# A change to a kernel

A Trainium2 kernel in raw Bass. Each change is traced through the code before it is run; then its result is given, and at the end why.

## The inputs

From the reference program:

~~~python
D_MODEL = 1024
BATCH = 1
SEQ = 2048
DEPTH = 1
MLA_HEADS = 4
QK_NOPE_DIM = 128
QK_ROPE_DIM = 64
QK_DIM = QK_NOPE_DIM + QK_ROPE_DIM
V_HEAD_DIM = 128
Q_LORA_RANK = 512
KV_LORA_RANK = 256
MLA_WIDTH = MLA_HEADS * V_HEAD_DIM
ROPE_THETA = 10000.0
Q_BLOCK = 128
POOL_WINDOWS = (2, 4, 8, 16)
POOL_GROUPS = len(POOL_WINDOWS)
POOL_WIDTH = D_MODEL - MLA_WIDTH
POOL_GROUP_DIM = POOL_WIDTH // POOL_GROUPS
MIX_WIDTH = MLA_WIDTH + POOL_WIDTH
IN_SPLITS = (Q_LORA_RANK, KV_LORA_RANK, QK_ROPE_DIM, MLA_WIDTH, POOL_WIDTH, POOL_WIDTH)
IN_WIDTH = sum(IN_SPLITS)
RMS_EPS = 1e-6
LN_EPS = 1e-5
N_META = 16
MIX_WIDTH_2 = D_MODEL
ATTN_WIDTH = MIX_WIDTH_2 // 2
HGRN_WIDTH = MIX_WIDTH_2 - ATTN_WIDTH
ATTN_HEADS = 8
ATTN_HEAD_DIM = ATTN_WIDTH // ATTN_HEADS
KV_RANK = 128
IDX_HEADS = 4
IDX_DIM = 64
TOPK_MAX = 256
HGRN_EXPAND = 128
HGRN_HEADS = HGRN_WIDTH // HGRN_EXPAND
HGRN_CHUNK = 64
REL_BUCKETS = 32
REL_MAX_DIST = 128
DN_ALPHA = (2 * DEPTH) ** 0.25
EPS = 1e-6
def setup_inputs(seed=0):
    out = dict(first_inputs(seed))
    for name, value in second_inputs(seed + 1).items():
        if name != "x":
            out[name + "_2"] = value
    return out
def setup_inputs(seed=0):
    import zlib
    import numpy as np
    out = dict(_drawn_inputs(seed))
    spreads = {}
    factors = {'q_norm_g': 8.0,
     'w_uq': 3.011,
     'kv_norm_g': 8.0,
     'pool_scale': 3.042,
     'ln_b': 2.718,
     'meta_tokens_2': 7.056,
     'rel_bias_2': 8.0,
     'kv_norm_g_2': 8.0,
     'hgrn_norm_g_2': 2.89,
     'ln_b_2': 2.676}
    for name, (base, spread) in spreads.items():
        noise = np.random.default_rng([zlib.crc32(name.encode()), seed]).standard_normal(out[name].shape)
        drawn = base * np.exp(spread * noise) if base else spread * noise
        out[name] = __import__('jax').numpy.asarray(drawn.astype(out[name].dtype))
    for name, factor in factors.items():
        out[name] = (out[name] * factor).astype(out[name].dtype)
    return out
~~~

## The kernel

This version passes the check below. Parts that the changes do not touch are left out, as marked.

~~~python
import concourse.bass as bass
import numpy as np
from concourse import mybir
from contextlib import ExitStack
D = 1024
S = 2048
P = 128
KC = D // P
TB = 512
G = S // TB
NB = S // P
BG = TB // P
# ... lines 13 to 19 left out
HALO = 16
META = 16
H2, DH2 = 8, 64
HI = 4
# ... lines 24 to 29 left out
HUGE = 3e38
# ... lines 31 to 33 left out
VEC = {}
# ... lines 35 to 38 left out
    VEC[_name] = _at
# ... lines 40 to 72 left out
def second_steps(g):
    first = BG * g
# ... lines 75 to 77 left out
    for pair in range(2):
# ... lines 79 to 84 left out
        for lev in range(len(LEVELS) + 1):
# ... lines 86 to 109 left out
def keys_of(i):
    return (i + 1) * P
# ... lines 112 to 214 left out
def program(nc, A, out_t):
    f32, bf16, i32 = mybir.dt.float32, mybir.dt.bfloat16, mybir.dt.int32
    ALU, ACT, AX = mybir.AluOpType, mybir.ActivationFunctionType, mybir.AxisListType
    u8, u16 = mybir.dt.uint8, mybir.dt.uint16
    x1_t = nc.dram_tensor("x1_t", (P, KC, S), f32, kind="Internal").ap()
# ... lines 220 to 222 left out
    ctx = ExitStack()
    with ctx:
        def sem(name):
            return ctx.enter_context(nc.semaphore(name))
        def alloc(stack, name, shape, dt=f32):
            return stack.enter_context(nc.sbuf_tensor(name, shape, dt))
        ring = [alloc(ctx, f"weights{i}", [P, KC * P]) for i in range(SLOTS)]
        ident = alloc(ctx, "ident", [P, P])
# ... lines 231 to 238 stand in the diff
        std = alloc(ctx, "std", [P, TB])
        rstd = alloc(ctx, "rstd", [P, TB])
        tmp = alloc(ctx, "tmp", [P, 2, TB])
        o_sb = alloc(ctx, "o_sb", [P, TB])
        stat = alloc(ctx, "stat", [P, 64])
# ... lines 244 to 269 left out
        ql = alloc(two, "ql", [P, H2, TB])
# ... lines 271 to 289 left out
        w_wi = alloc(two, "w_wi", [P, KC, HI])
# ... lines 291 to 295 left out
        two.close()
# ... lines 297 to 312 stand in the diff
        o_acc = [ctx.enter_context(nc.psum_tensor(f"o_acc{i}", [P, TB], f32)) for i in range(2)]
        tile_ready = sem("tile_ready")
        drained = [sem(f"drained{i}") for i in range(RING)]
# ... lines 316 to 322 stand in the diff
        dve_step = sem("dve_step")
# ... lines 324 to 338 left out
        squared = sem("squared")
        scaled = sem("scaled")
        x_out = sem("x_out")
        stored = sem("stored")
# ... lines 343 to 355 left out
        h_free = sem("h_free")
        o_squared = sem("o_squared")
        u_meta = sem("u_meta")
# ... lines 359 to 373 left out
        stored2 = sem("stored2")
        block = ctx.enter_context(nc.Block())
        def counter(semaphore):
            count = [0]
            def step(eng, ins):
                count[0] += 1
# ... lines 380 to 385 stand in the diff
            n = T[name]
            eng.wait_ge(drained[n % RING], n // RING + 1)
        def bank(*name):
            return banks[T[name] % RING]
        def drains(ins, *name):
            ins.then_inc(drained[T[name] % RING], 1)
        def sq_view(buf):
            return buf[:].rearrange("p (k t) -> p k t", k=KC)
        POOL_STEPS = 4 + (0 + 1 + 2 + 3) + 4
# ... lines 395 to 400 stand in the diff
                                              in1=bank(tag + "out", g, c)[:], op0=ALU.mult, op1=ALU.add), tag + "out", g, c)
            wait_tile(dve, tag + "mean", g)
            drains(V.tensor_scalar(rstd[:], bank(tag + "mean", g)[:], -1.0 / D, None, ALU.mult), tag + "mean", g)
            wait_drained(dve, tag + "mean", g)
            V.tensor_tensor(x_t[:], x_t[:], rstd[:].unsqueeze(1).broadcast_to([P, KC, TB]), ALU.add).then_inc(centred, 1)
            wait_drained(dve, tag + "var", g)
            dve.wait_ge(centred, g + 1 + (0 if tag == "1" else G))
# ... lines 408 to 412 left out
            V.tensor_tensor(x_t[:], x_t[:], rstd[:].unsqueeze(1).broadcast_to([P, KC, TB]), ALU.mult).then_inc(scaled, 1)
# ... lines 414 to 435 left out
        def halved(ap, w):
            return ap.rearrange("p e (n t) -> p (e n) t", t=2 * w)
        @block.sync
        def _(sp):
            for dst, src in ((ident[:], A["ident"]), (vec[:], A["vec"]), (pool_w[:], A["pool_w"]),
                             (pool_cnt[:], A["pool_cnt"]), (pos_qi[:], A["pos_q"]),
                             (pos_i, A["pos_k"].broadcast_to([P, S])), (w_ukv, A["w_ukv"])):
# ... lines 443 to 460 stand in the diff
                    for dst, src in SECOND_CONSTANTS:
# ... lines 462 to 468 stand in the diff
                    load_x(name[1], x1_t)
                if sent >= SLOTS:
                    wait_tile(sp, *STREAM[sent - SLOTS][3])
# ... lines 472 to 483 stand in the diff
            step = counter(pool_step)
# ... lines 485 to 490 left out
            for g in range(G):
                for j in range(4):
                    wait_drained(pool, "u", g, j)
                    step(pool, pool.tensor_copy(u_in[:, j, 0:HALO], halo[:, j, :]))
                    src = u_in[:, j, :]
                    for s in range(j + 1):
# ... lines 497 to 501 left out
                        dst = u_sum[:, s % 2, :]
# ... lines 503 to 505 left out
                        src = dst
# ... lines 507 to 510 left out
            pool.wait_ge(win_summed, 4 * G)
# ... lines 512 to 515 left out
            pool.wait_ge(t5_here, 16)
# ... lines 517 to 522 stand in the diff
                        n = level_no(g, pair, k)
                        if k >= 2:
                            pool.wait_ge(lev_made, n - 1)
                        b, e = halved(hb, w), halved(he[k % 2], w)
# ... lines 527 to 544 left out
        def _(act):
# ... lines 546 to 551 left out
            def latents(tag, g, n, sq, gain, before):
                for j in range(n):
                    wait_tile(act, tag, g, j)
                    step(act, A_(sq[:, j, :], bank(tag, g, j)[:], ACT.Square))
                    if j == 0 and before is not None:
                        wait_tile(act, *before)
                    drains(A_(lat[:, j, :], bank(tag, g, j)[:], ACT.Copy, scale=vec[:, gain + j:gain + j + 1]), tag, g, j)
            def root(name, width, e, free=None):
# ... lines 560 to 562 left out
                drains(A_(std[:], bank(*name)[:], ACT.Sqrt, scale=1.0 / width, bias=eps[:, e:e + 1]), *name)
            act.wait_ge(const_here, 16 * 7)
            act.wait_ge(const_made, 5)
            for g in range(G):
# ... lines 567 to 573 stand in the diff
                    drains(A_(val[:, BG * g + b, :], bank("v", g, b)[:], ACT.Copy), "v", g, b)
# ... lines 575 to 582 stand in the diff
                    drains(A_(q_nope[:, h, :], bank("q_nope", g, h)[:], ACT.Copy), "q_nope", g, h)
                for j in range(4):
                    wait_tile(act, "gate_a", g, j)
                    drains(A_(gate[:, j, :], bank("gate_a", g, j)[:], ACT.Silu), "gate_a", g, j)
                for j in range(4):
                    wait_tile(act, "u", g, j)
                    if g == 0 and j == 0:
                        act.wait_ge(q_rotated, 1)
# ... lines 591 to 597 stand in the diff
                        i, h = units[u - 1]
                        for c in range(S // TB):
                            m = (H1 * BG * g + u - 1) * (S // TB) + c
                            wait_tile(act, "prob_t", i, h, c)
                            if m >= PT_SLOTS:
                                act.wait_ge(pv_done, m - PT_SLOTS + 1)
                            drains(A_(prob_t[:, m % PT_SLOTS, :], bank("prob_t", i, h, c)[:], ACT.Copy), "prob_t", i, h, c)
                    if u < len(units):
                        n = H1 * BG * g + u
                        act.wait_ge(row_max, n + 1)
                        p = probs[:, (n % 2) * S:(n % 2 + 1) * S]
                        A_(p, p, ACT.Exp, scale=QK_DIM ** -0.5, bias=stat[:, 8 + n % 2:9 + n % 2],
# ... lines 610 to 624 stand in the diff
            drains(A_(c_t[:, 0:META], bank("m_c")[:, 0:META], ACT.Copy, scale=vec[:, VEC["kv_g2"]:VEC["kv_g2"] + 1]), "m_c")
            wait_tile(act, "m_c_sq")
            drains(A_(std[:, 0:META], bank("m_c_sq")[:, 0:META], ACT.Sqrt, scale=1.0 / P, bias=eps[:, 0:1]), "m_c_sq")
            act.wait_ge(lb_arg, 1)
            A_(lb[:, 0, :], lb[:, 0, :], ACT.Exp).then_inc(lb_exp, 1)
            for h in range(H3):
                wait_tile(act, "m_f", h)
                drains(A_(probs[:, h * META:(h + 1) * META], bank("m_f", h)[:, 0:META], ACT.Sigmoid), "m_f", h)
            act.wait_ge(f_made, 1)
            A_(probs[:, 0:H3 * META], probs[:, 0:H3 * META], ACT.Ln).then_inc(f_log, 1)
            wait_tile(act, "m_i")
            drains(A_(h_i[0:META, 0, :], bank("m_i")[0:META, :], ACT.Copy), "m_i")
            act.wait_ge(lev_diff_meta, 1)
            A_(probs[:, 256:256 + H3 * META], probs[:, 256:256 + H3 * META], ACT.Exp).then_inc(u_meta, 1)
            wait_tile(act, "m_k_t")
            drains(A_(kd_t[0:META, 0, :], bank("m_k_t")[0:META, :], ACT.Copy), "m_k_t")
            def relus(i, c):
                wide_ = index_chunks(i)[c][1]
                for h in range(HI):
# ... lines 644 to 647 left out
                    drains(A_(tmp[:, m % 2, 0:wide_], bank("index", i, c, h)[:, 0:wide_], ACT.Relu,
                              scale=DH2 ** -0.5), "index", i, c, h)
            def counts_of(i, h, slot):
                for r in rounds_at(i, h, slot):
                    keys = slice(keys_of(i + 1) - keys_by_act(i + 1), keys_of(i + 1))
                    act.wait_ge(mid_made, rounds_before(i + 1) + r + 1)
# ... lines 654 to 659 stand in the diff
                        h = st[2]
# ... lines 661 to 664 left out
                        elif h == 0:
                            act.wait_ge(u_meta, 2)
                        wait_tile(act, *st)
                        drains(A_(hf[:, h % 2, :], bank(*st)[:], ACT.Sigmoid), *st)
                    elif kind == "hq":
# ... lines 670 to 673 left out
                        drains(A_(hqb[:, h % 2, :], bank(*st)[:], ACT.Silu), *st)
                        if h % 2 == 1:
# ... lines 676 to 683 stand in the diff
                    elif kind == "i":
                        for b in range(BG):
                            wait_tile(act, "i", g, b)
                            drains(A_(h_i[:, b, :], bank("i", g, b)[:], ACT.Copy), "i", g, b)
# ... lines 688 to 691 left out
                    elif kind == "c":
                        wait_tile(act, *st)
                        step(act, A_(tmp[:, 0, :], bank(*st)[:], ACT.Square))
                        drains(A_(c_t[:, g * TB:(g + 1) * TB], bank(*st)[:], ACT.Copy, scale=vec[:, VEC["kv_g2"]:VEC["kv_g2"] + 1]), *st)
# ... lines 696 to 708 left out
                    elif kind == "level":
                        pair, lev = st[2], st[3]
# ... lines 711 to 713 left out
                    elif kind == "decayed":
# ... lines 715 to 717 left out
                        A_(he[1], hb, ACT.Exp).then_inc(lev_exp, 1)
                        act.wait_ge(lev_diff, 15 * (2 * g + pair + 1))
                        A_(he[0], he[0], ACT.Exp).then_inc(lev_exp, 1)
                        for b in range(BG):
                            wait_tile(act, "kd_t", g, pair, b)
                            drains(A_(kd_t[:, b // 2, (b % 2) * 256:(b % 2) * 256 + 256], bank("kd_t", g, pair, b)[:, 0:256],
                                      ACT.Copy), "kd_t", g, pair, b)
                    elif kind == "chunk":
                        pair, b = st[2], st[3]
                        wait_tile(act, "o_h", g, pair, b)
                        drains(A_(hb[:, :, b * P:(b + 1) * P], bank("o_h", g, pair, b)[:, 0:256].rearrange("p (e t) -> p e t", e=2),
                                  ACT.Copy, scale=P ** -0.5), "o_h", g, pair, b)
                    elif kind == "h_norm":
                        pair = st[2]
# ... lines 732 to 738 stand in the diff
                        for e in range(2):
                            wait_tile(act, "h_sq", g, pair, e)
                            act.wait_ge(std_read, H_STD[(g, 2 * pair + e)])
                            drains(A_(std[:], bank("h_sq", g, pair, e)[:], ACT.Sqrt, scale=1.0 / P, bias=eps[:, 0:1]),
# ... lines 743 to 745 left out
                A_(gate[:], gate[:], ACT.Silu).then_inc(gates_made, 1)
                units = dsa_units(g)
                for u in range(len(units) + 4):
# ... lines 749 to 756 left out
                    if 1 <= u <= len(units):
                        i, h = units[u - 1]
                        for c in range(prob_tiles(i)):
# ... lines 760 to 766 left out
                            drains(A_(prob_t[:, m % PT_SLOTS, 0:wide_], bank("p2_t", i, h, c)[:, 0:wide_], ACT.Copy), "p2_t", i, h, c)
                    if u < len(units):
# ... lines 769 to 774 left out
                        p = probs[:, (n % 2) * S:(n % 2) * S + keys_of(i)]
                        A_(p, p, ACT.Exp, bias=stat[:, 8 + n % 2:9 + n % 2],
                           accum_out=sums2[:, i % 2, h:h + 1]).then_inc(probs2_made, 1)
                        if h == H2 - 1:
                            act.wait_ge(pm_arg, i + 1)
# ... lines 780 to 795 stand in the diff
            V = nc.vector
# ... lines 797 to 842 left out
            for g in range(G):
# ... lines 844 to 857 left out
                for j, w in enumerate(POOL_W):
                    dve.wait_ge(win_summed, 4 * g + j + 1)
                    src, u = u_sum[:, j % 2, HALO:], u_in[:, j, HALO:]
                    if g == 0:
                        step(dve, V.tensor_tensor(src[:, 0:HALO], src[:, 0:HALO], pool_cnt[:, j, :], ALU.mult))
                    V.scalar_tensor_tensor(out=lat[:, j, :], in0=src, scalar=1.0 / w, in1=u,
                                           op0=ALU.mult, op1=ALU.subtract).then_inc(pooled, 1)
                for j in range(4):
# ... lines 866 to 873 stand in the diff
                    if u < len(units):
# ... lines 875 to 878 left out
                        if n >= 2:
                            wait_tile(dve, "prob_t", *prev_unit(units, u, g, 2), S // TB - 1)
                        for c in range(S // TB):
                            wait_tile(dve, "score", i, h, c)
                            drains(V.tensor_tensor_reduce(out=probs[:, (n % 2) * S + c * TB:(n % 2) * S + (c + 1) * TB],
                                                          in0=bank("score", i, h, c)[:], in1=mask[:, c * TB:(c + 1) * TB],
                                                          scale=1.0, scalar=-HUGE, op0=ALU.add, op1=ALU.max,
# ... lines 886 to 891 left out
                    if 2 <= u and units[u - 2][1] == H1 - 1:
# ... lines 893 to 899 stand in the diff
                        i = units[u - 1][0]
# ... lines 901 to 949 left out
            dve.wait_ge(u_meta, 1)
            V.tensor_tensor(me, me, mk, ALU.mult).then_inc(lev_diff_meta, 1)
# ... lines 952 to 958 stand in the diff
                    wait_drained(dve, "f", g, h)
                    step(dve, V.tensor_scalar(hf[:, e, :], hf[:, e, :], lb[:, 1, h:h + 1], lb[:, 0, h:h + 1], ALU.mult, ALU.add))
                step(dve, V.tensor_scalar(hk, hf, -1.0, 1.0, ALU.mult, ALU.add))
                V.tensor_scalar(hf, hf, 1e-19, None, ALU.max).then_inc(f_made, 1)
                dve.wait_ge(f_log, 2 + 2 * g + pair)
                for e in range(2):
                    for b in range(BG):
                        src = hf[:, e, b * P:(b + 1) * P]
# ... lines 967 to 972 left out
            def finish_heads(g, pair):
                dve.wait_ge(gates_made, 3 * g + 1 + pair)
                for e in range(2):
                    h = 2 * pair + e
                    wait_drained(dve, "h_sq", g, pair, e)
                    V.reciprocal(rstd[:], std[:]).then_inc(std_read, 1)
# ... lines 979 to 986 stand in the diff
                for h in range(HI):
                    m = index_adds_before(i) + c * HI + h
                    wait_drained(dve, "index", i, c, h)
                    w = wi[:, i % BG, h:h + 1]
                    src = tmp[:, m % 2, 0:wide_]
                    if h == 0:
                        V.tensor_scalar(dst, src, w, None, ALU.mult).then_inc(index_added, 1)
# ... lines 994 to 1028 left out
            def select(i, part):
                n = keys_of(i)
                out = sel[:, i % 2, 0:n]
                if not needs_topk(i):
                    if part == 0:
                        if n > P:
# ... lines 1035 to 1041 stand in the diff
                    step(dve, V.tensor_scalar(steps_[:], counts[:], enough(i), -HUGE, ALU.is_lt, ALU.mult))
# ... lines 1043 to 1069 left out
                        select(i + 1, part)
# ... lines 1071 to 1080 stand in the diff
                        gates(g, 0)
                    elif kind == "hq" and st[2] == H3 - 1:
                        gates(g, 1)
# ... lines 1084 to 1097 left out
                    elif kind == "wi":
                        wait_tile(dve, *st)
                        drains(V.tensor_scalar(wi[:].rearrange("p b h -> p (b h)"), bank(*st)[:, 0:BG * HI], HI ** -0.5, None,
                                               ALU.mult), *st)
                    elif kind == "level":
# ... lines 1103 to 1108 stand in the diff
                            decayed(g, pair, 0)
                        if lev + 1 < len(LEVELS):
                            decayed(g, pair, lev + 1)
                        for e in range(2):
                            wait_tile(dve, "level", g, pair, lev, e)
                            if lev > 0:
                                wait_drained(dve, "level", g, pair, lev - 1, e)
                            drains(V.copy_predicated(ha[:, e, :].rearrange("p (b t) -> p b t", b=BG),
# ... lines 1117 to 1150 left out
                for u in range(len(units) + 4):
                    if u < len(units):
                        i, h = units[u]
                        n = H2 * BG * g + u
                        if h == 0:
# ... lines 1156 to 1160 left out
                            src = bank("score_m", i)[:, 0:P].rearrange("p (h m) -> p h m", h=H2)
# ... lines 1162 to 1179 left out
                        wait_tile(dve, "near", i, h)
# ... lines 1181 to 1187 left out
                        wait_drained(dve, "near", i, h)
# ... lines 1189 to 1194 left out
                    if ended(units, u, 3) is not None:
                        i = ended(units, u, 3)
# ... lines 1197 to 1203 stand in the diff
                        i = ended(units, u, 2)
# ... lines 1205 to 1209 left out
                        dve.wait_ge(pvm_done, i + 1)
# ... lines 1211 to 1217 stand in the diff
            M = nc.tensor.matmul
# ... lines 1219 to 1225 left out
            def project(name, rhs, chunks):
                n = WSLOT[name]
                pe.wait_ge(w_here[n % SLOTS], 16 * (n // SLOTS + 1))
                claim(*name)
                for k in range(chunks):
                    ins = M(bank(*name)[:], ring[n % SLOTS][:, k * P:(k + 1) * P], rhs[:, k, :],
                            start=(k == 0), stop=(k == chunks - 1))
                ins.then_inc(tile_ready, 1)
            def squares(name, rhs, chunks):
                claim(*name)
                for k in range(chunks):
                    ins = M(bank(*name)[:], ones[:], rhs[:, k, :], start=(k == 0), stop=(k == chunks - 1))
                ins.then_inc(tile_ready, 1)
# ... lines 1239 to 1252 stand in the diff
                    claim(*name)
                    for j in range(2):
                        ins = M(bank(*name)[:], w_ukv[:, j, h * P:(h + 1) * P], lat[:, j, :], start=(j == 0), stop=(j == 1))
                    ins.then_inc(tile_ready, 1)
                for b in range(BG):
                    name = ("v", g, b)
                    claim(*name)
                    for j in range(2):
# ... lines 1261 to 1272 stand in the diff
                for j in range(4):
# ... lines 1274 to 1280 stand in the diff
                    claim(*name)
                    M(bank(*name)[:], pool_w[:, j, :], lat[:, j, :], start=True, stop=True).then_inc(tile_ready, 1)
                units = mla_units(g)
                for u in range(len(units) + 2):
                    if u < len(units):
# ... lines 1286 to 1291 left out
                        if g == 0 and u == 0:
                            for hh in range(H1):
                                wait_drained(pe, "k_nope", G - 1, hh)
# ... lines 1295 to 1335 left out
                    wait_drained(pe, "o_t", BG * g + b)
# ... lines 1337 to 1346 stand in the diff
                    ins = M(bank("1var", g)[:], ones[:], sq_view(probs)[:, c, :], start=(c == 0), stop=(c == KC - 1))
# ... lines 1348 to 1350 left out
            M(bank("t5_row")[0:H2, 0:3 * P], rel, t5_hot, start=True, stop=True).then_inc(tile_ready, 1)
            pe.wait_ge(t5_here, 32)
            for j in range(4):
                claim("t5", j)
                M(bank("t5", j)[:], anti, index[:, j * TB:(j + 1) * TB], start=True, stop=True).then_inc(tile_ready, 1)
# ... lines 1356 to 1392 left out
            def index_scores(i, c):
                b = i % BG
                at, wide_ = index_chunks(i)[c]
                for h in range(HI):
                    claim("index", i, c, h)
# ... lines 1398 to 1408 stand in the diff
                        for j in range(4):
# ... lines 1410 to 1416 stand in the diff
                    elif kind == "c_sq":
                        wait_drained(pe, "c", g)
                        claim(*st)
                        M(bank(*st)[:], ones[:], tmp[:, 0, :], start=True, stop=True).then_inc(tile_ready, 1)
                    elif kind == "ql":
# ... lines 1422 to 1424 left out
                        M(bank(*st)[:], w[:, st[2] * P:(st[2] + 1) * P], qa[:, st[2] // 2, :], start=True, stop=True).then_inc(tile_ready, 1)
                    elif kind == "v2":
# ... lines 1427 to 1430 left out
                        M(bank(*st)[:], c_t[:, at:at + P], w[:, 0:TB], start=True, stop=True).then_inc(tile_ready, 1)
                    elif kind == "wi":
# ... lines 1433 to 1439 stand in the diff
                        pair, lev = st[2], st[3]
                        if lev < len(LEVELS):
                            pe.wait_ge(lev_made, level_no(g, pair, lev) + 1)
# ... lines 1443 to 1468 left out
                    elif kind == "chunk":
# ... lines 1470 to 1474 left out
                        for e in range(2):
                            h = 2 * pair + e
                            dst = bank("o_h", g, pair, b)[:, e * P:(e + 1) * P]
# ... lines 1478 to 1564 left out
                for b in range(BG):
# ... lines 1566 to 1575 stand in the diff
                    ins = M(bank("2var", g)[:], ones[:], sq_view(probs)[:, c, :], start=(c == 0), stop=(c == KC - 1))
# ... lines 1577 to 1599 left out
    for pair in range(2):
# ... lines 1601 to 1662 left out
    out = nc.dram_tensor("out_t", (P, KC, S), mybir.dt.float32, kind="ExternalOutput").ap()
# ... lines 1664 to 1666 left out
~~~

## The check

Each version is built for the chip and then run in the instruction-level simulator with its race detector on. The run must end, and the outputs must be finite and agree with the reference within bounds. A version can fail by a data race, a semaphore race, a deadlock, NaN or inf, wrong values, a read of memory that it has not written, or a refusal by the build. The simulator fills memory that was never written with NaN and refuses most reads of bytes that still belong to an earlier tile.

## Change 1, to the kernel above

~~~diff
--- before.py
+++ after.py
@@ -231,8 +231,7 @@
         ones = alloc(ctx, "ones", [P, P])
         vec = alloc(ctx, "vec", [P, NVEC])
         eps = alloc(ctx, "eps", [P, 2])
-        x_t = alloc(ctx, "x_t", [P, KC, TB])
-        y_t = alloc(ctx, "y_t", [P, KC, TB])
+        even_odd = [alloc(ctx, f"group_{n}", [P, KC, TB]) for n in ("even", "odd")]
         probs = alloc(ctx, "probs", [P, 2 * S])
         prob_t = alloc(ctx, "prob_t", [P, PT_SLOTS, TB])
         gate = alloc(ctx, "gate", [P, 4, TB])
@@ -297,16 +296,25 @@
         mask_i = probs[:, S:S + KC * P].bitcast(i32)
         anti, rel, t5_hot, t5_row = qa[:, 1, 0:P], qa[0:32, 3, 0:H2], qa[0:32, 0, 0:3 * P], qa[0:H2, 2, 0:3 * P]
         hf, hk, hb, hqb = (probs[:, n * 1024:(n + 1) * 1024].rearrange("p (e t) -> p e t", e=2) for n in range(4))
-        he = (y_t[:, 0:2, :], ql[:, 0:2, :])
         hx = (hf, ql[:, 2:4, :])
-        ha = y_t[:, 2:4, :]
         h_i = sel[:, :, :].bitcast(f32).rearrange("p a n -> p (a n)").rearrange("p (b n) -> p b n", b=BG)
         kd_t = prob_t[:, 0:2, :]
-        near = x_t[:, 0:4, :].rearrange("p k t -> p (k t)").rearrange("p (h n) -> p h n", h=H2)
-        x_hi = x_t[:, 4:8, :].rearrange("p k t -> p (k t)")
-        rank = (x_hi[:, 0:1024].bitcast(u16), probs[:, 3072:4096].bitcast(u16))
-        above = (x_hi[:, 1024:1536].bitcast(u8), probs[:, 0:512].bitcast(u8))
-        band = (x_hi[:, 1536:2048].bitcast(u8), probs[:, 512:1024].bitcast(u8))
+        def x_of(g):
+            return even_odd[g % 2]
+        def y_of(g):
+            return even_odd[(g + 1) % 2]
+        def he_of(g):
+            return y_of(g)[:, 0:2, :], ql[:, 0:2, :]
+        def ha_of(g):
+            return y_of(g)[:, 2:4, :]
+        def near_of(g):
+            return x_of(g)[:, 0:4, :].rearrange("p k t -> p (k t)").rearrange("p (h n) -> p h n", h=H2)
+        def selecting(i):
+            n = keys_of(i)
+            if i % BG == 0:
+                return probs[:, 0:512].bitcast(u8)[:, 0:n], probs[:, 512:1024].bitcast(u8)[:, 0:n], probs[:, 3072:4096].bitcast(u16)[:, 0:n]
+            x_hi = x_of(i // BG)[:, 4:8, :].rearrange("p k t -> p (k t)")
+            return x_hi[:, 1024:1536].bitcast(u8)[:, 0:n], x_hi[:, 1536:2048].bitcast(u8)[:, 0:n], x_hi[:, 0:1024].bitcast(u16)[:, 0:n]
         def tested(i):
             return sel[:, i % 2, 0:keys_of(i)] if i % BG != 0 else ql[:, 4, :].bitcast(u8)[:, 0:keys_of(i)]
         banks = [ctx.enter_context(nc.psum_tensor(f"bank{i}", [P, TB], f32)) for i in range(RING)]
@@ -316,7 +324,7 @@
         w_here = [sem(f"w_here{i}") for i in range(SLOTS)]
         const_here = sem("const_here")
         ukv_here = sem("ukv_here")
-        x_here = sem("x_here")
+        x_here = [sem(f"x_here{i}") for i in range(2)]
         ident_made = sem("ident_made")
         const_made = sem("const_made")
         act_step = sem("act_step")
@@ -380,6 +388,8 @@
                 ins.then_inc(semaphore, 1)
                 eng.wait_ge(semaphore, count[0])
             return step
+        def wait_x(eng, g, before):
+            eng.wait_ge(x_here[g % 2], 32 * (before + 1))
         def wait_tile(eng, *name):
             eng.wait_ge(tile_ready, T[name] + 1)
         def wait_drained(eng, *name):
@@ -395,6 +405,7 @@
         def prev_unit(units, u, g, back):
             return units[u - back] if u >= back else mla_units(g - 1)[u - back]
         def out_norm(tag, g, dve, step, V):
+            x_t = x_of(g)
             for c in range(KC):
                 wait_tile(dve, tag + "out", g, c)
                 drains(V.scalar_tensor_tensor(out=x_t[:, c, :], in0=x_t[:, c, :], scalar=ALPHA,
@@ -443,18 +454,18 @@
                 sp.dma_start(dst, src).then_inc(const_here, 16)
             def load_x(g, src):
                 for k in range(0, KC, 4):
-                    sp.dma_start(x_t[:, k:k + 4, :], src[:, k:k + 4, g * TB:(g + 1) * TB]).then_inc(x_here, 16)
+                    sp.dma_start(x_of(g)[:, k:k + 4, :], src[:, k:k + 4, g * TB:(g + 1) * TB]).then_inc(x_here[g % 2], 16)
             sent = 0
             for name, arr, idx, _ in STREAM:
                 if name[0] == "kv" and name[2] == 0:
-                    if name[1] > 0:
-                        wait_tile(sp, "krope", name[1] - 1, 1)
+                    if name[1] > 1:
+                        wait_tile(sp, "krope", name[1] - 2, 1)
                     load_x(name[1], A["x_t"])
                 if name[0] == "xq" and name[2] == 0:
                     if name[1] == 0:
-                        wait_tile(sp, "krope", G - 1, 1)
+                        wait_tile(sp, "krope", G - 2, 1)
                     else:
-                        sp.wait_ge(stored, 16 * name[1])
+                        wait_tile(sp, "1out", name[1] - 1, KC - 1)
                     load_x(name[1], A["x_t"])
                 if name[0] == "m_c":
                     sp.wait_ge(stored, 16 * G)
@@ -462,7 +473,7 @@
                         sp.dma_start(dst, src).then_inc(const2_here, 16)
                 if name[0] == "f" and name[2] == 0:
                     if name[1] > 0:
-                        sp.wait_ge(stored2, 16 * name[1])
+                        wait_tile(sp, "2out", name[1] - 1, KC - 1)
                     load_x(name[1], x1_t)
                 if name[0] == "2out" and name[2] == 0:
                     sp.wait_ge(row_max2, H2 * BG * (name[1] + 1))
@@ -472,12 +483,6 @@
                 src = A[arr][idx]
                 sp.dma_start(ring[sent % SLOTS][:, 0:src.shape[1]], src).then_inc(w_here[sent % SLOTS], 16)
                 sent += 1
-                if name[0] in ("1out", "2out") and name[2] == KC - 1:
-                    g = name[1]
-                    first = name[0] == "1out"
-                    sp.wait_ge(x_out, g + 1 + (0 if first else G))
-                    dst = x1_t if first else out_t
-                    sp.dma_start(dst[:, :, g * TB:(g + 1) * TB], x_t[:]).then_inc(stored if first else stored2, 16)
             sp.wait_ge(stored2, 16 * G)
         @block.gpsimd
         def _(pool):
@@ -517,6 +522,9 @@
             pool.dma_start(index[:].rearrange("p (h n) -> p h n", h=H2),
                            bass.AP(t5_rows.tensor, 0, [[1, P], [3 * P, H2], [1, NEAR]])).then_inc(t5_here, 16)
             for g in range(G):
+                he, near = he_of(g), near_of(g)
+                if g > 0:
+                    pool.wait_ge(stored2, 16 * g)
                 for pair in range(2):
                     pool.wait_ge(f_summed, 2 * g + pair + 1)
                     for k, w in enumerate(LEVELS):
@@ -567,7 +575,7 @@
                 rope_tables(g)
                 if g > 0:
                     wait_tile(act, "kv_sq", g - 1)
-                latents("kv", g, 2, y_t, VEC["kv_g"], ("v", g - 1, BG - 1) if g else None)
+                latents("kv", g, 2, prob_t, VEC["kv_g"], ("v", g - 1, BG - 1) if g else None)
                 root(("kv_sq", g), KVR, 0, (k_normed, g) if g else None)
                 for b in range(BG):
                     wait_tile(act, "v", g, b)
@@ -575,8 +583,8 @@
             for g in range(G):
                 rope_tables(G + g)
                 if g > 0:
-                    wait_tile(act, "1out", g - 1, KC - 1)
-                latents("xq", g, 4, y_t, VEC["q_g"], ("v", G - 1, BG - 1) if g == 0 else ("mix", g - 1, 3))
+                    act.wait_ge(stored, 16 * g)
+                latents("xq", g, 4, y_of(g), VEC["q_g"], ("v", G - 1, BG - 1) if g == 0 else ("mix", g - 1, 3))
                 root(("q_sq", g), QR, 0, (k_normed, G) if g == 0 else (scaled, g))
                 for h in range(H1):
                     wait_tile(act, "q_nope", g, h)
@@ -591,7 +599,7 @@
                     drains(A_(u_in[:, j, HALO:], bank("u", g, j)[:], ACT.Copy), "u", g, j)
                 for j in range(4):
                     wait_tile(act, "gate_b", g, j)
-                    drains(A_(y_t[:, 4 + j, :], bank("gate_b", g, j)[:], ACT.Silu), "gate_b", g, j)
+                    drains(A_(y_of(g)[:, 4 + j, :], bank("gate_b", g, j)[:], ACT.Silu), "gate_b", g, j)
                 units = mla_units(g)
                 for u in range(len(units) + 1):
                     if u > 0:
@@ -610,15 +618,17 @@
                            accum_out=stat[:, 16 + n % 8:17 + n % 8]).then_inc(probs_made, 1)
                 act.wait_ge(centred, g + 1)
                 for c in range(KC):
-                    A_(sq_view(probs)[:, c, :], x_t[:, c, :], ACT.Square).then_inc(squared, 1)
+                    A_(sq_view(probs)[:, c, :], x_of(g)[:, c, :], ACT.Square).then_inc(squared, 1)
                 root(("1var", g), D, 1)
                 for c in range(KC):
                     act.wait_ge(scaled, g + 1)
-                    ins = A_(x_t[:, c, :], x_t[:, c, :], ACT.Identity, scale=vec[:, VEC["ln_g"] + c:VEC["ln_g"] + c + 1],
+                    ins = A_(x_of(g)[:, c, :], x_of(g)[:, c, :], ACT.Identity, scale=vec[:, VEC["ln_g"] + c:VEC["ln_g"] + c + 1],
                              bias=vec[:, VEC["ln_b"] + c:VEC["ln_b"] + c + 1])
                     if c < KC - 1:
                         step(act, ins)
                 ins.then_inc(x_out, 1)
+                act.wait_ge(x_out, g + 1)
+                act.dma_start(x1_t[:, :, g * TB:(g + 1) * TB], x_of(g)[:]).then_inc(stored, 16)
             second_begins(act)
             wait_tile(act, "m_c")
             A_(tmp[:, 0, 0:META], bank("m_c")[:, 0:META], ACT.Square).then_inc(lb_exp, 1)
@@ -654,6 +664,7 @@
                     A_(tested(i + 1)[:, keys], index[:, keys], ACT.Sign, scale=-1.0, bias=mids[:, r:r + 1],
                        accum_out=signs[:, r:r + 1]).then_inc(signs_summed, 1)
             for g in range(G):
+                he = he_of(g)
                 for st in second_steps(g):
                     kind = st[0]
                     if kind == "f":
@@ -676,8 +687,10 @@
                             act.wait_ge(f_made, 2 + 2 * g + h // 2)
                             A_(hf, hf, ACT.Ln).then_inc(f_log, 1)
                     elif kind == "gate_h":
+                        if g > 0:
+                            act.wait_ge(stored2, 16 * g)
                         wait_tile(act, *st)
-                        drains(A_(y_t[:, 4 + st[2], :], bank(*st)[:], ACT.Copy), *st)
+                        drains(A_(y_of(g)[:, 4 + st[2], :], bank(*st)[:], ACT.Copy), *st)
                     elif kind == "gate2":
                         wait_tile(act, *st)
                         drains(A_(gate[:, st[2], :], bank(*st)[:], ACT.Copy), *st)
@@ -732,7 +745,7 @@
                         for b in range(BG):
                             wait_drained(act, "o_h", g, pair, b)
                         A_(hk, hb, ACT.Square).then_inc(o_squared, 1)
-                        gates = y_t[:, 4:7, :] if pair == 0 else y_t[:, 7, :]
+                        gates = y_of(g)[:, 4:7, :] if pair == 0 else y_of(g)[:, 7, :]
                         for j in (range(3) if pair == 0 else (3,)):
                             wait_drained(act, "gate_h", g, j)
                         A_(gates, gates, ACT.Silu).then_inc(gates_made, 1)
@@ -780,16 +793,18 @@
                             A_(p_meta[:], p_meta[:], ACT.Exp).then_inc(pm_made, 1)
                 act.wait_ge(centred, G + g + 1)
                 for c in range(KC):
-                    A_(sq_view(probs)[:, c, :], x_t[:, c, :], ACT.Square).then_inc(squared, 1)
+                    A_(sq_view(probs)[:, c, :], x_of(g)[:, c, :], ACT.Square).then_inc(squared, 1)
                 act.wait_ge(std_read, N_STD[g])
                 root(("2var", g), D, 1)
                 for c in range(KC):
                     act.wait_ge(scaled, G + g + 1)
-                    ins = A_(x_t[:, c, :], x_t[:, c, :], ACT.Identity, scale=vec[:, VEC["ln_g2"] + c:VEC["ln_g2"] + c + 1],
+                    ins = A_(x_of(g)[:, c, :], x_of(g)[:, c, :], ACT.Identity, scale=vec[:, VEC["ln_g2"] + c:VEC["ln_g2"] + c + 1],
                              bias=vec[:, VEC["ln_b2"] + c:VEC["ln_b2"] + c + 1])
                     if c < KC - 1:
                         step(act, ins)
                 ins.then_inc(x_out, 1)
+                act.wait_ge(x_out, G + g + 1)
+                act.dma_start(out_t[:, :, g * TB:(g + 1) * TB], x_of(g)[:]).then_inc(stored2, 16)
         @block.vector
         def _(dve):
             step = counter(dve_step)
@@ -866,8 +881,8 @@
                     wait_tile(dve, "mix", g, j)
                     wait_drained(dve, "gate_b", g, j)
                     ps = VEC["pool_scale"] + j
-                    drains(V.scalar_tensor_tensor(out=y_t[:, 4 + j, :], in0=bank("mix", g, j)[:], scalar=vec[:, ps:ps + 1],
-                                                  in1=y_t[:, 4 + j, :], op0=ALU.mult, op1=ALU.mult), "mix", g, j)
+                    drains(V.scalar_tensor_tensor(out=y_of(g)[:, 4 + j, :], in0=bank("mix", g, j)[:], scalar=vec[:, ps:ps + 1],
+                                                  in1=y_of(g)[:, 4 + j, :], op0=ALU.mult, op1=ALU.mult), "mix", g, j)
                 units = mla_units(g)
                 dve.wait_ge(pool_step, POOL_STEPS * (g + 1))
                 for u in range(len(units) + 2):
@@ -893,7 +908,7 @@
                         i = units[u - 2][0]
                         b = i % BG
                         wait_tile(dve, "o_t", i)
-                        drains(V.tensor_tensor(y_t[:, 0:4, b * P:(b + 1) * P],
+                        drains(V.tensor_tensor(y_of(g)[:, 0:4, b * P:(b + 1) * P],
                                                bank("o_t", i)[:].rearrange("p (j t) -> p j t", j=4),
                                                gate[:, :, b * P:(b + 1) * P], ALU.mult), "o_t", i)
                     if 1 <= u <= len(units) and units[u - 1][1] == H1 - 1:
@@ -952,7 +967,7 @@
             wait_tile(dve, "m_u")
             drains(V.tensor_copy(state[:], bank("m_u")[:].rearrange("p (h v) -> p h v", h=H3)), "m_u")
             wait_drained(dve, "m_u")
-            V.memset(ha, 0.0).then_inc(u_meta, 1)
+            V.memset(ha_of(0), 0.0).then_inc(u_meta, 1)
             def gates(g, pair):
                 for e in range(2):
                     h = 2 * pair + e
@@ -979,8 +994,8 @@
                     dve.wait_ge(std_read, H_STD[(g, h)] + 1)
                     step(dve, V.tensor_tensor(hb[:, e, :], hb[:, e, :], rstd[:], ALU.mult))
                     hg = VEC["hgrn_g"]
-                    V.scalar_tensor_tensor(out=y_t[:, 4 + h, :], in0=hb[:, e, :], scalar=vec[:, hg:hg + 1],
-                                           in1=y_t[:, 4 + h, :], op0=ALU.mult, op1=ALU.mult).then_inc(h_free, 1)
+                    V.scalar_tensor_tensor(out=y_of(g)[:, 4 + h, :], in0=hb[:, e, :], scalar=vec[:, hg:hg + 1],
+                                           in1=y_of(g)[:, 4 + h, :], op0=ALU.mult, op1=ALU.mult).then_inc(h_free, 1)
             def add_index(i, c):
                 at, wide_ = index_chunks(i)[c]
                 dst = index[:, at:at + wide_]
@@ -1035,7 +1050,7 @@
                             step(dve, V.memset(sel[:, i % 2, 0:n - P], 0.0))
                         V.tensor_copy(sel[:, i % 2, n - P:n], causal[:]).then_inc(sel_made, 1)
                     return
-                above_, band_, rank_ = (a[i % BG == 0][:, 0:n] for a in (above, band, rank))
+                above_, band_, rank_ = selecting(i)
                 low, high, quota = stat[:, 48:49], stat[:, 49:50], stat[:, 52:53]
                 x = index[:, 0:n]
                 if part == 0:
@@ -1071,10 +1086,11 @@
             def decayed(g, pair, lev):
                 w = LEVELS[lev]
                 lev_wait(g, pair, lev)
-                x, e_, k_, q_ = (halved(a, w) for a in (hx[lev % 2], he[lev % 2], hk, hqb))
+                x, e_, k_, q_ = (halved(a, w) for a in (hx[lev % 2], he_of(g)[lev % 2], hk, hqb))
                 step(dve, V.tensor_tensor(x[:, :, 0:w], e_[:, :, 0:w], k_[:, :, 0:w], ALU.mult))
                 V.tensor_tensor(x[:, :, w:2 * w], e_[:, :, w:2 * w], q_[:, :, w:2 * w], ALU.mult).then_inc(lev_made, 1)
             for g in range(G):
+                he, ha, near = he_of(g), ha_of(g), near_of(g)
                 for st in second_steps(g):
                     kind = st[0]
                     if kind == "i":
@@ -1103,6 +1119,7 @@
                         pair, lev = st[2], st[3]
                         if lev == 0:
                             if pair == 0 and g > 0:
+                                dve.wait_ge(stored2, 16 * g)
                                 step(dve, V.memset(ha, 0.0))
                             for e in range(2):
                                 wait_drained(dve, "hq", g, 2 * pair + e)
@@ -1197,7 +1214,7 @@
                         b = i % BG
                         dve.wait_ge(gates_made, 3 * g + 3)
                         wait_tile(dve, "o2_t", i)
-                        drains(V.tensor_tensor(y_t[:, 0:4, b * P:(b + 1) * P],
+                        drains(V.tensor_tensor(y_of(g)[:, 0:4, b * P:(b + 1) * P],
                                                bank("o2_t", i)[:].rearrange("p (j t) -> p j t", j=4),
                                                gate[:, :, b * P:(b + 1) * P], ALU.mult), "o2_t", i)
                     if ended(units, u, 2) is not None:
@@ -1211,7 +1228,7 @@
                         V.tensor_tensor(o_sb[:].rearrange("p (h d) -> p h d", h=H2),
                                         o_acc[i % 2][:].rearrange("p (h d) -> p h d", h=H2),
                                         stat[:, 32:40].unsqueeze(2).broadcast_to([P, H2, DH2]), ALU.mult).then_inc(o2_scaled, 1)
-                dve.wait_ge(x_here, 32 * (2 * G + 2 * g + 2))
+                wait_x(dve, g, G + 2 * (g // 2) + 1)
                 out_norm("2", g, dve, step, V)
         @block.tensor
         def _(pe):
@@ -1239,14 +1256,14 @@
             pe.wait_ge(const_here, 16 * 7)
             pe.wait_ge(const_made, 5)
             for g in range(G):
-                pe.wait_ge(x_here, 32 * (g + 1))
+                wait_x(pe, g, g // 2)
                 for j in range(2):
-                    project(("kv", g, j), x_t, KC)
+                    project(("kv", g, j), x_of(g), KC)
                 for j in range(2):
-                    project(("krope", g, j), x_t, KC)
+                    project(("krope", g, j), x_of(g), KC)
                 for j in range(2):
                     wait_drained(pe, "kv", g, j)
-                squares(("kv_sq", g), y_t, 2)
+                squares(("kv_sq", g), prob_t, 2)
                 pe.wait_ge(k_normed, g + 1)
                 for h in range(H1):
                     name = ("k_nope", g, h)
@@ -1261,12 +1278,12 @@
                         ins = M(bank(*name)[:], lat[:, j, b * P:(b + 1) * P], w_ukv[:, 2 + j, :], start=(j == 0), stop=(j == 1))
                     ins.then_inc(tile_ready, 1)
             for g in range(G):
-                pe.wait_ge(x_here, 32 * (G + g + 1))
+                wait_x(pe, g, G // 2 + g // 2)
                 for j in range(4):
-                    project(("xq", g, j), x_t, KC)
+                    project(("xq", g, j), x_of(g), KC)
                 for j in range(4):
                     wait_drained(pe, "xq", g, j)
-                squares(("q_sq", g), y_t, 4)
+                squares(("q_sq", g), y_of(g), 4)
                 pe.wait_ge(q_normed, g + 1)
                 for h in range(H1):
                     project(("q_nope", g, h), lat, 4)
@@ -1274,7 +1291,7 @@
                     project(("q_rope", g, j), lat, 4)
                 for tag in ("gate_a", "u", "gate_b"):
                     for j in range(4):
-                        project((tag, g, j), x_t, KC)
+                        project((tag, g, j), x_of(g), KC)
                 for j in range(4):
                     name = ("mix", g, j)
                     pe.wait_ge(pooled, 4 * g + j + 1)
@@ -1337,10 +1354,10 @@
                 for j in range(4):
                     wait_drained(pe, "mix", g, j)
                 for c in range(KC):
-                    project(("1out", g, c), y_t, KC)
+                    project(("1out", g, c), y_of(g), KC)
                 for c in range(KC):
                     wait_drained(pe, "1out", g, c)
-                squares(("1mean", g), x_t, KC)
+                squares(("1mean", g), x_of(g), KC)
                 claim("1var", g)
                 for c in range(KC):
                     pe.wait_ge(squared, KC * g + c + 1)
@@ -1398,11 +1415,12 @@
                     M(bank("index", i, c, h)[:, 0:wide_], qi[:, h, b * P:(b + 1) * P], ki[:, at:at + wide_],
                       start=True, stop=True).then_inc(tile_ready, 1)
             for g in range(G):
-                pe.wait_ge(x_here, 32 * (2 * G + 2 * g + 1))
+                wait_x(pe, g, G + 2 * (g // 2))
+                he, ha = he_of(g), ha_of(g)
                 for st in second_steps(g):
                     kind = st[0]
                     if kind in SECOND_CHUNKS:
-                        project(st, x_t, KC)
+                        project(st, x_of(g), KC)
                     elif kind == "i":
                         for b in range(BG):
                             claim("i", g, b)
@@ -1410,7 +1428,7 @@
                             w = weights(("w_i", (g,), j))
                             for b in range(BG):
                                 for k in (2 * j, 2 * j + 1):
-                                    ins = M(bank("i", g, b)[:], x_t[:, k, b * P:(b + 1) * P], w[:, (k % 2) * TB:(k % 2 + 1) * TB],
+                                    ins = M(bank("i", g, b)[:], x_of(g)[:, k, b * P:(b + 1) * P], w[:, (k % 2) * TB:(k % 2 + 1) * TB],
                                             start=(k == 0), stop=(k == KC - 1))
                                 if j == 3:
                                     ins.then_inc(tile_ready, 1)
@@ -1433,7 +1451,7 @@
                         claim(*st)
                         for b in range(BG):
                             for k in range(KC):
-                                ins = M(bank(*st)[:, b * HI:(b + 1) * HI], x_t[:, k, b * P:(b + 1) * P], w_wi[:, k, :],
+                                ins = M(bank(*st)[:, b * HI:(b + 1) * HI], x_of(g)[:, k, b * P:(b + 1) * P], w_wi[:, k, :],
                                         start=(k == 0), stop=(k == KC - 1))
                         ins.then_inc(tile_ready, 1)
                     elif kind == "level":
@@ -1566,10 +1584,10 @@
                     wait_drained(pe, "o2_t", BG * g + b)
                 pe.wait_ge(h_free, H3 * (g + 1))
                 for c in range(KC):
-                    project(("2out", g, c), y_t, KC)
+                    project(("2out", g, c), y_of(g), KC)
                 for c in range(KC):
                     wait_drained(pe, "2out", g, c)
-                squares(("2mean", g), x_t, KC)
+                squares(("2mean", g), x_of(g), KC)
                 claim("2var", g)
                 for c in range(KC):
                     pe.wait_ge(squared, KC * (G + g) + c + 1)
~~~

### Trace

1. Hunks in order.
 - `x_t`, `y_t` become `even_odd`, two tensors of the same shape. `he`, `ha`, `near`, `above`/`band`/`rank` become `he_of`, `ha_of`, `near_of`, `selecting`, with `x_of(g)` on parity g%2 and `y_of(g)` on the other.
 - `x_here` becomes two semaphores, waited on through `wait_x(eng, g, before)` at 32*(before+1).
 - SP: loads go to `x_of(g)`. Waits change to `krope` g-2, `1out` g-1 and `2out` g-1. Both stores leave SP.
 - Pool: per-group `he`, `near`, and a `stored2` wait.
 - ACT: kv squares go to `prob_t`; new `stored`/`stored2` waits; both stores are issued here.
 - DVE: `y_of`/`x_of` names, a `stored2` wait before the `ha` memset, and `wait_x` before the second norm.
 - PE: `wait_x` at each group; operands renamed.

2. Load counts. With G = 4, each parity gets two kv loads, two xq loads, then an `f` load and a `2out` reload for each of two groups. Each load is two DMAs of 16.
 - kv: `wait_x(pe, g, g // 2)` gives 32 for g=0,1 and 64 for g=2,3.
 - xq: `G // 2 + g // 2` gives 96 and 128.
 - `f`: `G + 2 * (g // 2)` gives 160 for g=0,1 and 224 for g=2,3; the reload adds one load, 192 and 256.
 The total per parity is 8 loads, 256, so the constants match.

3. Can a later load's increments satisfy an earlier wait? On even, kv 2 is issued after tile `krope` (0,1), which PE made after its wait at 32. xq 0 follows `krope` (2,1), after the wait at 64. xq 2 follows `1out` (1,7), after the wait at 96. On odd, xq 1 follows `1out` (0,7), and PE had passed all kv waits by then. The `2out` reload follows `row_max2`, behind PE's use of the `f` load. DVE waits for the reload before `out_norm`; `f` of g+2 needs `2out` of g+1, and PE makes that only after the squares of group g. Two generations never mix on one semaphore.

4. First pass buffers. Is group 3's x in odd overwritten by the xq 0 squares, since `y_of(0)` is odd? ACT writes there after `wait_tile(act, tag, g, j)` for xq 0. PE issues those tiles after `krope` (3,1), and matmuls complete in order. Even is reloaded for xq 0 after `wait_tile(sp, "krope", G - 2, 1)`, its last reader. Both are ordered.

5. kv squares in `prob_t`. ACT writes slots 0 and 1 (`kd_t = prob_t[:, 0:2, :]` shows that both exist). PE waits for the `kv` drains, and `squares(("kv_sq", g), prob_t, 2)` reads them. The drain of each slot follows the square on ACT with a `step` wait. At g=1 ACT waits for tile `kv_sq` 0. After g=3 the first `prob_t` transpose tile lies far behind `kv_sq` 3 on PE. `w_ukv` and `pos_i` are views whose definitions are left out, so aliasing between them and `prob_t` cannot be settled here.

6. xq group changes. Group 0 normalises x in even while SP loads xq 1 into odd. Odd was `y_of(0)`; its last reader is `1out` (0,7), and SP waits for exactly that tile. At g=1, `y_of(1)` is even, which the store of group 0 reads. ACT executes `act.wait_ge(stored, 16 * g)` = 16 before the latents' first square. DVE's writes to `y_of(1)[:, 4 + j]` follow `gate_b` drains from ACT, and its writes to `[:, 0:4]` read back through later tiles, so they sit behind that wait too. The xq 2 load into even follows `1out` (1,7), behind `mix` drains and hence behind the same wait. Group 3 repeats this with 48.

7. Does losing the old SP wait on `x_out` expose shared scratch? PE can start xq 1 while ACT and DVE finish group 0. PE writes only claimed banks there. `std` is protected by `(scaled, g)` in the `q_sq` root; `lat` by `("mix", g - 1, 3)`. `probs` is read by PE's `1var` before its tile is drained, and DVE waits for that drain. Removing the SP wait opens nothing seen.

8. The ACT store. The first seven `Identity` instructions each pass through `step`; the last increments `x_out`, and `act.wait_ge(x_out, g + 1)` precedes the DMA. The Trainium skill's DMA page has ACT issuing HWDGE transfers, with completion signalled only at the full 16. The value is 16 for each store, and ACT waits for the previous store before issuing the next. The second pass uses `G + g + 1`, reaching 8. Dtypes agree, SBUF to DRAM.

9. Into the second pass. At `m_c` SP still waits for `stored` 64, so x1 is complete and group 3's odd buffer is free. `f` 0 loads even, last read as `y_of(3)` by `1out` (3,7), before that wait. `V.memset(ha_of(0), 0.0)` writes odd: DVE has waited for `m_u`. Stores of group 3 finish before SP sends the `m_c` weights, and PE's `m_u` comes after `m_c`. Ordered.

10. Second pass, g=1: `y_of(1)` is even, which the store to `out_t` reads. The three engines that can touch it first are checked: Pool has `pool.wait_ge(stored2, 16 * g)` before writing `he`; ACT waits before the `gate_h` copy; DVE waits before the `ha` memset. ACT's `A_(he[0], ...)` comes after `lev_diff`, thus after Pool. DVE's `o2_t` products come much later. For g=3 the value is 48.

11. `f` 1 loads odd after `2out` (0,7). Odd held `he`, `ha` and gates of group 0; PE waited for `h_free` and the `o2_t` drains before `2out`, so the other engines' uses precede it. x1 is only read. `near_of(g)` and `x_hi` overlay `x_of(g)`; the reload waits for `row_max2` at 32*(g+1) as earlier, though Pool's write lines are left out.

12. Selection: `selecting(i)` takes the `probs` branch at i % BG == 0, the first block of a group; otherwise `x_of(i // BG)` is the current group's. Both branches return above, band, rank in the unpacking order, each cut to n.

13. Names. `he`, `ha`, `near` are assigned at each engine's loop top, and nested functions look them up when called. `decayed` uses `he_of(g)`. The memset before the loop uses `ha_of(0)`. Whether an omitted line uses a name before assignment cannot be seen. Space is unchanged: two 16 KiB tensors per partition replace two.

14. Deadlock: each new SP wait names a tile whose weights were already sent. ACT waits on its own earlier DMA. Pool waits for `stored2` g, which needs only group g-1's work. No cycle appears.

15. No fault follows from the printed lines. The riskiest new access is the reuse of the x buffer as the next group's `y`, under an outgoing store, closed by `act.wait_ge(stored, 16 * g)` and the three `stored2` waits. The unseen aliases of `prob_t` remain the main doubt. The forecast is a pass.

Verdict before the run: it passes the check (chance of passing: 79 in 100).

### Result

The version passed the check.

## Why change 1 passed

A near version failed with a semaphore race:

~~~text
SemaphoreRace: PE (I-14846) waits for semaphore $113 x_here >= 32, which can be met by SP (I-59) (incremented it to 16), SP (I-60) (incremented it to 32) and also by SP (I-65) (incremented it to 48), SP (I-66) (incremented it to 64): on hardware the wait may pass after either.
~~~

From that version to this one:

~~~diff
--- before.py
+++ after.py
@@ -325,5 +325,5 @@
         const_here = sem("const_here")
         ukv_here = sem("ukv_here")
-        x_here = sem("x_here")
+        x_here = [sem(f"x_here{i}") for i in range(2)]
         ident_made = sem("ident_made")
         const_made = sem("const_made")
@@ -389,4 +389,6 @@
                 eng.wait_ge(semaphore, count[0])
             return step
+        def wait_x(eng, g, before):
+            eng.wait_ge(x_here[g % 2], 32 * (before + 1))
         def wait_tile(eng, *name):
             eng.wait_ge(tile_ready, T[name] + 1)
@@ -453,5 +455,5 @@
             def load_x(g, src):
                 for k in range(0, KC, 4):
-                    sp.dma_start(x_of(g)[:, k:k + 4, :], src[:, k:k + 4, g * TB:(g + 1) * TB]).then_inc(x_here, 16)
+                    sp.dma_start(x_of(g)[:, k:k + 4, :], src[:, k:k + 4, g * TB:(g + 1) * TB]).then_inc(x_here[g % 2], 16)
             sent = 0
             for name, arr, idx, _ in STREAM:
@@ -1227,5 +1229,5 @@
                                         o_acc[i % 2][:].rearrange("p (h d) -> p h d", h=H2),
                                         stat[:, 32:40].unsqueeze(2).broadcast_to([P, H2, DH2]), ALU.mult).then_inc(o2_scaled, 1)
-                dve.wait_ge(x_here, 32 * (2 * G + 2 * g + 2))
+                wait_x(dve, g, G + 2 * (g // 2) + 1)
                 out_norm("2", g, dve, step, V)
         @block.tensor
@@ -1255,5 +1257,5 @@
             pe.wait_ge(const_made, 5)
             for g in range(G):
-                pe.wait_ge(x_here, 32 * (g + 1))
+                wait_x(pe, g, g // 2)
                 for j in range(2):
                     project(("kv", g, j), x_of(g), KC)
@@ -1277,5 +1279,5 @@
                     ins.then_inc(tile_ready, 1)
             for g in range(G):
-                pe.wait_ge(x_here, 32 * (G + g + 1))
+                wait_x(pe, g, G // 2 + g // 2)
                 for j in range(4):
                     project(("xq", g, j), x_of(g), KC)
@@ -1414,5 +1416,5 @@
                       start=True, stop=True).then_inc(tile_ready, 1)
             for g in range(G):
-                pe.wait_ge(x_here, 32 * (2 * G + 2 * g + 1))
+                wait_x(pe, g, G + 2 * (g // 2))
                 he, ha = he_of(g), ha_of(g)
                 for st in second_steps(g):
~~~

What the near version got wrong is the semaphore that counts the x loads. With two buffers, SP may issue the load for group 1 while group 0's is still in flight: `if name[1] > 1:` puts no wait before it. On one `x_here`, PE's first wait for 32 could then be met by SP (I-59) and (I-60) or by SP (I-65) and (I-66), which is what the near version's message reports. The hazard is real on the chip too: the Trainium skill's DMA page says that two DMAs in flight on one semaphore can satisfy a wait before the first has landed, and asks for one semaphore per in-flight slot.

This version does that by parity: `.then_inc(x_here[g % 2], 16)` with `eng.wait_ge(x_here[g % 2], 32 * (before + 1))`. Group 1's load now raises the other semaphore. The next load on the even one is kv 2, issued only after `wait_tile(sp, "krope", name[1] - 2, 1)`; PE makes that tile after passing its wait at 32. The rule comes from the message and the DMA page.

The other risk, overwriting a buffer under an outgoing store, is closed by `act.wait_ge(stored, 16 * g)` and the `stored2` waits on Pool, ACT and DVE.

The trace in hindsight. Steps 2 and 3 decided it: the per-parity counts 32, 64, 96, 128, 160/224 and 192/256 recount correctly, and no later load on a semaphore is issued before the earlier wait is passed. Step 3 did not mention that a single shared semaphore would fail, though its argument is the one that matters.

Steps 5, 7, 11 and 13 rested partly on left-out lines: the aliases of `w_ukv` and `pos_i`, the shared scratch, Pool's use of `near`, and names used in omitted lines. The pass settles these doubts for the simulator's run; it settles nothing about the chip.

To carry over. When one buffer with DMA loads becomes two, check that loads that may now be in flight together do not raise the same semaphore where a wait on it counts only some of them, and that each later load on a semaphore is issued only after the earlier wait on it has passed or after the loads which that wait counted have landed.
